# A change to a kernel

A Trainium2 kernel in raw Bass. Each change is traced through the code before it is run; then its result is given, and at the end why.

## The inputs

From the reference program:

~~~python
D_MODEL = 1024
BATCH = 1
SEQ = 1024
DEPTH = 1
MIX_WIDTH = D_MODEL
SB_HEADS = 8
SB_HEAD_DIM = 64
SB_WIDTH = SB_HEADS * SB_HEAD_DIM
SB_SCALE = SB_HEAD_DIM ** -0.5
MLA_HEADS = 4
QK_NOPE = 128
QK_ROPE = 64
V_DIM = 128
Q_LORA = 256
KV_LORA = 128
MLA_WIDTH = MLA_HEADS * V_DIM
MLA_SCALE = (QK_NOPE + QK_ROPE) ** -0.5
ROPE_BASE = 10000.0
IN_COLS = 3 * SB_WIDTH + Q_LORA + KV_LORA + QK_ROPE
D_FF = 4 * D_MODEL
BLOCK_Q = 128
NORM_EPS = 1e-6
_first_inputs = first_inputs
_narrow_inputs = first_inputs
DEPTH_2 = 2
BLOCK = 128
HEAD_DIM = 64
N_HEADS_FOX = 16
N_HEADS_DIL = 16
WIDTH_FOX = N_HEADS_FOX * HEAD_DIM
WIDTH_DIL = N_HEADS_DIL * HEAD_DIM
DIL_PATTERNS = ((128, 1), (512, 4), (2048, 16))
N_HEADS_RET = 4
RET_QK_DIM = 256
RET_V_DIM = 512
RET_CHUNK = 128
ROT_BASE = 10000.0
EPS = 1e-6
NEG = -1e30
N_EVEN = (DEPTH_2 + 1) // 2
N_ODD = DEPTH_2 // 2
EVEN_IN = 4 * WIDTH_FOX + N_HEADS_FOX + 4 * WIDTH_DIL
EVEN_MIX = WIDTH_FOX + WIDTH_DIL
f32 = jnp.float32
def setup_inputs(seed=0):
    out = dict(first_inputs(seed))
    for name, value in second_inputs(seed + 1).items():
        if name != "x":
            out[name + "_2"] = value
    return out
def setup_inputs(seed=0):
    import zlib
    import numpy as np
    out = dict(_drawn_inputs(seed))
    spreads = {}
    factors = {'even_norm_2': 8.0, 'even_b_f_2': 3.947, 'odd_norm_2': 64.0, 'final_norm_2': 7.38}
    for name, (base, spread) in spreads.items():
        noise = np.random.default_rng([zlib.crc32(name.encode()), seed]).standard_normal(out[name].shape)
        drawn = base * np.exp(spread * noise) if base else spread * noise
        out[name] = __import__('jax').numpy.asarray(drawn.astype(out[name].dtype))
    for name, factor in factors.items():
        out[name] = (out[name] * factor).astype(out[name].dtype)
    return out
~~~

## The kernel

This version passes the check below. Parts that the changes do not touch are left out, as marked.

~~~python
from contextlib import ExitStack
import numpy as np
import concourse.bass as bass
from concourse import mybir
ALU = mybir.AluOpType
ACT = mybir.ActivationFunctionType
F32 = mybir.dt.float32
FR = mybir.dt.float32r
BF16 = mybir.dt.bfloat16
I32 = mybir.dt.int32
P = 128
SEQ = 1024
D = 1024
KT = D // P
TT = SEQ // P
# ... lines 16 to 30 left out
RET_HEADS, RET_QK, RET_V = 4, 256, 512
# ... lines 32 to 39 left out
        self.sem = sem
        self.base = 0
    def at(self, v):
        return v + self.base
    def close(self, counts):
        self.base += counts
def shape_tables():
# ... lines 47 to 50 left out
    times = ((dist >= 0) & (dist <= 128)) * 1 + ((dist >= 0) & (dist <= 512) & (dist % 4 == 0)) * 1 \
# ... lines 52 to 65 left out
def program(nc, x, positions, attn_norm_g, w_in, q_a_norm_g, w_q_b, kv_a_norm_g, w_kv_b, sb_out_norm_g,
# ... lines 67 to 76 left out
    ps = top.enter_context(nc.psum_tensor("ps", [P, 8, HALF], F32))
# ... lines 78 to 100 left out
    dense_out = sem("dense_out")
    added = sem("added")
# ... lines 103 to 108 left out
    v_turned = sem("v_turned")
    v_out_act = sem("v_out_act")
    v_out_dve = sem("v_out_dve")
# ... lines 112 to 163 left out
    UH = sb0("u_hi", [P, KT, SEQ], FR)
    UL = sb0("u_lo", [P, KT, SEQ], FR)
    ident = sb0("ident", [P, P])
# ... lines 167 to 179 left out
    flat = lambda g: g.rearrange("a n -> (a n)")
    one = lambda g: g.rearrange("a k n -> (a k) n")
# ... lines 182 to 184 left out
    with nc.Block() as block:
# ... lines 186 to 198 left out
        def _(pool):
            nc.gpsimd.memset(ident[:], 0.0).then_inc(step_pool.sem, 1)
# ... lines 201 to 211 left out
            nc.gpsimd.tensor_copy(ident16[:], ident[:]).then_inc(step_pool.sem, 1)
# ... lines 213 to 237 left out
    def norm_stage(stage, segments, src=None, resident=None, dest=None, in_place=False, hi=None, lo=None, save=None,
                   ahead=None, opening=True, beside=None):
# ... lines 240 to 258 left out
        with block:
# ... lines 260 to 292 left out
            def _(act):
# ... lines 294 to 302 left out
                if turning:
                    for t in range(TT):
                        for g in range(ng):
                            n = ng * t + g
                            act.wait_ge(turned.sem, turned.at(n + 1))
                            nc.scalar.activation(hi[place(t, g)], banks(n), ACT.Copy).then_inc(hi_done.sem, 1)
            @block.vector
            def _(dve):
# ... lines 311 to 341 left out
                for t in range(TT):
                    if turning:
                        for g in range(ng):
                            n = ng * t + g
                            dve.wait_ge(hi_done.sem, hi_done.at(n + 1))
                            nc.vector.tensor_tensor(lo[place(t, g)], banks(n), hi[place(t, g)].bitcast(F32),
# ... lines 348 to 351 left out
            def _(pe):
                if ahead is not None:
                    w_open_pe(pe, ahead[0], opening)
                if turning:
                    for t in range(TT):
                        pe.wait_ge(normed.sem, normed.at(t + 1))
                        for g in range(ng):
# ... lines 359 to 361 left out
                            for c, k in enumerate(groups[g]):
                                last = nc.tensor.transpose(ps[:, n % 4, c * P:c * P + P],
                                                           xn[:, t % 2, k * P:k * P + P], ident[:])
# ... lines 365 to 378 left out
            lo_done.close(ng * TT)
        if dest is not None:
            for m in h_out:
# ... lines 382 to 388 stand in the diff
        W = sum(w for _, w, _ in segments)
        NK = W // P
        GROUPS = (range(0, TT // 2), range(TT // 2, TT))
        GT_ = TT // 2
        xt = resident if src is None else sb("x", [P, TT, W])
        NG = NK + len(more) * KT
        gain_rows = sb("gain_rows", [NG, P])
        gains = gain_cols if more else sb("gains", [P, NK])
        loads = ns + len(more)
# ... lines 398 to 400 left out
        scaled = sb("scaled", [P, TT, ns, P]) if diagonal is None else diagonal
# ... lines 402 to 405 left out
        def bank(n):
            return ps[:, n % 8, :]
# ... lines 408 to 411 left out
        with block:
            @block.sync
            def _(sp):
# ... lines 415 to 417 left out
                for i, g in enumerate(more):
# ... lines 419 to 425 left out
                if ahead is not None:
                    w, per, unit = ahead
# ... lines 428 to 433 left out
            def _(pool):
                if ahead is not None:
                    w, per, unit = ahead
# ... lines 437 to 440 left out
                if beside is not None:
                    beside(pool)
            @block.scalar
            def _(act):
# ... lines 445 to 464 left out
                nc.scalar.activation(gains[:], bank(7)[:, 0:NG], ACT.Copy).then_inc(gain_out.sem, 1)
# ... lines 466 to 468 left out
                for n in range(2 * NK):
                    act.wait_ge(turned.sem, turned.at(n + 1))
                    nc.scalar.activation(hi[place(n)], bank(n), ACT.Copy, scale=gains[:, n % NK:n % NK + 1])\
                        .then_inc(hi_done.sem, 1)
            @block.vector
            def _(dve):
# ... lines 475 to 507 left out
                def diagonals(g):
                    ss, v, ln, r, q = group_stat(g)
                    for i, t in enumerate(GROUPS[g]):
                        for s in range(ns):
                            last = nc.vector.tensor_scalar(scaled[:, t, s, :], ident[:], r[:, s, i:i + 1], None,
                                                           ALU.mult)
                        last.then_inc(normed.sem, 1)
                def lo_of(n):
                    k = n % NK
                    dve.wait_ge(hi_done.sem, hi_done.at(n + 1))
                    nc.vector.scalar_tensor_tensor(out=lo[place(n)], in0=bank(n), scalar=gains[:, k:k + 1],
                                                   in1=hi[place(n)].bitcast(F32), op0=ALU.mult, op1=ALU.subtract)\
# ... lines 520 to 528 left out
                        diagonals(1)
                    lo_of(n)
            @block.tensor
# ... lines 532 to 540 stand in the diff
                        pe.wait_ge(lo_done.sem, lo_done.at(n - 7))
                    for i, t in enumerate(GROUPS[g]):
                        if k == 0:
# ... lines 544 to 546 left out
                        last = nc.tensor.matmul(bank(n)[:, i * P:i * P + P], xt[:, t, k * P:k * P + P],
# ... lines 548 to 573 left out
    def turn_rows(pe, X, n):
# ... lines 575 to 577 left out
        for i, t in enumerate(TURN_GROUPS[g]):
            last = nc.tensor.transpose(turn_bank(n)[:, i * P:i * P + P], X[:, t, k * P:k * P + P], ident[:])
# ... lines 580 to 589 left out
    def turn_act(act, gain, twice=False):
# ... lines 591 to 596 left out
        for n in range(2 * KT):
# ... lines 598 to 603 left out
            nc.scalar.activation(UH[turn_place(n)], turn_bank(n), ACT.Copy, scale=gain_cols[:, k:k + 1])\
# ... lines 605 to 609 left out
    def turn_dve(dve, gain, twice=False):
        v, q = roots[:, 2, :], roots[:, 4, :]
        def lo_of(n):
            k = gain.start + n % KT
            dve.wait_ge(hi_done.sem, hi_done.at(n + 1))
            nc.vector.scalar_tensor_tensor(out=UL[turn_place(n)], in0=turn_bank(n), scalar=gain_cols[:, k:k + 1],
                                           in1=UH[turn_place(n)].bitcast(F32), op0=ALU.mult, op1=ALU.subtract)\
# ... lines 617 to 647 left out
        for t in range(TT):
            lo_of(KT + t)
            nc.vector.tensor_scalar(R[:, t * P:t * P + P], ident[:], ROOT[:, t:t + 1], None, ALU.mult)\
# ... lines 651 to 666 left out
    class Weights:
        def __init__(self, sb, slots, base=None):
# ... lines 669 to 671 left out
            hi = sb("w_hi", [P, slots - old, SEQ], FR)
            lo = sb("w_lo", [P, slots - old, SEQ], FR)
            self.raw, self.hi, self.lo = (Slots((parts.parts if base else []) + [t[:, s, :] for s in range(slots - old)])
                                          for parts, t in zip((base.raw, base.hi, base.lo) if base else (0, 0, 0),
                                                              (raw, hi, lo)))
    def w_load(sp, w, it, per, u, parts):
        sp.wait_ge(w_lo.sem, w_lo.at(it * per + u + 1))
        for dst, src in parts(w.raw[:, u % w.slots, :]):
# ... lines 680 to 682 left out
    def w_open_pe(pe, w, opening=True):
        pe.sem_inc(w_used.sem, w.slots - (1 if opening else 0))
# ... lines 685 to 688 left out
    def w_split(pool, w, it, per, u, loads=1, fresh=False, narrow=0):
# ... lines 690 to 695 left out
        raw, hi, lo = w.raw[:, s, :], w.hi[:, s, :], w.lo[:, s, :]
        if u < narrow:
            raw, hi, lo = apart(raw, RET_QK), together(hi, RET_QK), together(lo, RET_QK)
        nc.gpsimd.tensor_copy(hi, raw).then_inc(w_hi.sem, 1)
        pool.wait_ge(w_hi.sem, w_hi.at(it * per + u + 1))
        nc.gpsimd.tensor_tensor(lo, raw, hi.bitcast(F32), ALU.subtract).then_inc(w_lo.sem, 1)
    def w_arrived(pe, w, it, per, u):
        pe.wait_ge(w_lo.sem, w_lo.at(it * per + u + 1 + w.slots))
    def w_close(w, rounds, per, opening=True):
        w_lo.close(rounds * per + w.slots)
        w_used.close(rounds * per + w.slots - (1 if opening else 0))
# ... lines 707 to 709 left out
    def w_load_all(sp, w, rounds, per, unit, ahead):
        if not ahead:
# ... lines 712 to 721 left out
    def w_split_all(pool, w, rounds, per, ahead, narrow=0):
        if not ahead:
# ... lines 724 to 727 left out
            return
        with pool.Fori(0, rounds - 1) as it:
            for v in range(w.slots, w.slots + per):
# ... lines 731 to 736 stand in the diff
        if opens:
            ins.then_inc(w_used.sem, 1)
        nc.tensor.matmul(dst, lh, rl, start=False, stop=False)
        return nc.tensor.matmul(dst, ll, rh, start=False, stop=last)
    def w_tiles(w, u):
        s = u % w.slots
        return lambda k: (w.hi[:, s, k * P:k * P + P], w.lo[:, s, k * P:k * P + P])
    def dense_unit(w, u, dst, half, opens=False):
        tiles = w_tiles(w, u)
        for k in range(KT):
            last = product(dst, tiles(k), (UH[:, k, half * HALF:(half + 1) * HALF],
                                           UL[:, k, half * HALF:(half + 1) * HALF]), k == 0, k == KT - 1,
# ... lines 749 to 755 left out
    def out_unit(weight):
        rows = weight.rearrange("(k p) n -> p k n", p=P)
        return lambda it, u: lambda raw: [(raw.rearrange("p (k c) -> p k c", c=HALF),
                                           rows[:, 2 * u:2 * u + 2, bass.ds(it * HALF, HALF)])]
# ... lines 760 to 783 left out
    def stick_stage(stage, rounds, weight, bases, w):
# ... lines 785 to 787 left out
        ND = 2 * per
# ... lines 789 to 800 left out
        T = ps[:, 5, :]
        O = ps[:, 6, :]
        DENSE = ps[:, 7, :]
        CYCLES = 8
        NCY = CYCLES * rounds
        STEPS = 3 * CYCLES
# ... lines 807 to 846 left out
        with block:
# ... lines 848 to 853 left out
            def _(pool):
# ... lines 855 to 858 left out
                def split(p, u):
# ... lines 860 to 862 left out
                    pool.wait_ge(dense_done.sem, dense_done.at(ND * (p - 1) + 2 * u + 2))
                    pool.sem_inc(w_go.sem, 1)
                    nc.gpsimd.tensor_copy(w.hi[:, u, :], w.raw[:, u, :]).then_inc(w_hi.sem, 1)
# ... lines 866 to 869 left out
                def split_keys(p, hh):
# ... lines 871 to 874 left out
                    pool.wait_ge(dense_out.sem, dense_out.at(ND * p + 2))
# ... lines 876 to 896 left out
            def _(pe):
                def eighth(p, e, dst):
# ... lines 899 to 904 left out
                    for k in (2 * piece, 2 * piece + 1):
                        last = product(dst, tiles(k), (UH[:, k, at], UL[:, k, at]), k == 0, k == KT - 1)
                    if piece == 3:
                        last.then_inc(dense_done.sem, 1)
                def turn_v(p, g):
                    pe.wait_ge(dense_out.sem, dense_out.at(ND * p + ND))
                    if g:
                        pe.wait_ge(v_out_dve.sem, v_out_dve.at(2 * p + 1))
                    for c in range(4):
                        t = 4 * g + c
                        last = nc.tensor.transpose(DENSE[:, c * P:c * P + P], VN[:, t * P:t * P + P], ident[:])
# ... lines 916 to 934 left out
                def turn(h):
# ... lines 936 to 940 left out
                    for i, j in enumerate(js):
                        last = nc.tensor.transpose(T[:, i * P:i * P + P], probs_of(long, c)[:, j * P:j * P + P], ident[:])
                    last.then_inc(probs_turned.sem, 1)
                def weigh(h):
# ... lines 945 to 947 left out
                    if h % STEPS == 0:
# ... lines 949 to 956 left out
                for e in range(4 * ND):
                    eighth(0, e, ps[:, e // 4, :])
                pe.wait_ge(dense_out.sem, dense_out.at(ND))
                pe.wait_ge(step_pool.sem, step_pool.at(2))
                scores(LONG, 0)
# ... lines 962 to 968 stand in the diff
                    turn(h)
                    if k == 0 and exists(c + 2):
                        scores(LONG, c + 2)
                    if k == 2 and exists(c + 1):
# ... lines 973 to 978 stand in the diff
                            if e == 0:
                                pe.wait_ge(v_out_dve.sem, v_out_dve.at(2 * nxt))
                        eighth(nxt, e, DENSE)
                    if k == 1:
                        weigh(h - 1)
# ... lines 984 to 989 stand in the diff
                    u, half = n // 2, n % 2
                    if p and half == 0:
                        if u == 0:
# ... lines 993 to 997 left out
                    act.wait_ge(dense_done.sem, dense_done.at(ND * p + n + 1))
                    nc.scalar.activation(NEXT[u][:, half * HALF:(half + 1) * HALF], src, ACT.Copy,
                                         scale=SB_DIM ** -0.5 if u == 1 else 1.0).then_inc(dense_out.sem, 1)
                def split_of(p, hh, i):
# ... lines 1002 to 1005 left out
                    act.wait_ge(dense_out.sem, dense_out.at(ND * p + 2 + 2 * i))
# ... lines 1007 to 1024 left out
                def probs_out(h):
# ... lines 1026 to 1030 left out
                    nc.scalar.activation(PT[:, h % RING, 0:n], T[:, 0:n], ACT.Copy).then_inc(probs_out_act.sem, 1)
# ... lines 1032 to 1044 left out
                for n in range(ND):
# ... lines 1046 to 1056 left out
                for h in range(3 * NCY):
                    c, k = divmod(h, 3)
                    nxt = following(h)
                    s = h % STEPS
                    if nxt and s:
                        for e in eighths_at(h - 1):
                            if e % 4 == 3:
                                take_half(nxt, e // 4, DENSE)
# ... lines 1065 to 1078 left out
                    if s == 3 and h >= STEPS:
# ... lines 1080 to 1084 left out
            def _(dve):
# ... lines 1086 to 1091 left out
                def v_rows(p, g):
                    dve.wait_ge(v_turned.sem, v_turned.at(2 * p + g + 1))
                    nc.vector.tensor_copy(V[:, p % 2, 4 * g:4 * g + 4, :],
                                          DENSE.rearrange("p (t c) -> p t c", c=P)).then_inc(v_out_dve.sem, 1)
# ... lines 1096 to 1152 left out
    def even_stage(stage, kinds, rounds, weight, bases, b_f, w, after, X):
# ... lines 1154 to 1186 left out
        S = [ps[:, 0:2, :].rearrange("p b c -> p (b c)"), ps[:, 2:4, :].rearrange("p b c -> p (b c)")]
        T = [ps[:, 4, :], ps[:, 5, :]]
        O = ps[:, 6, :]
        HALF_BANK = (7, 1, 3, 7, 7, 1, 3, 7)
        ND = 8
# ... lines 1192 to 1228 left out
        with block:
# ... lines 1230 to 1265 left out
            def _(pool):
# ... lines 1267 to 1270 left out
                def split(pair, u):
                    s = u % w.slots
                    pool.wait_ge(w_raw[s].sem, w_raw[s].at((pair * 2 + u // 2 + 1) * 16))
                    pool.wait_ge(dense_done.sem, dense_done.at(ND * pair + 2 * u - 2))
                    pool.sem_inc(w_go.sem, 1)
                    nc.gpsimd.tensor_copy(w.hi[:, s, :], w.raw[:, s, :]).then_inc(w_hi.sem, 1)
# ... lines 1277 to 1286 left out
                def split_ahead(u):
                    pool.wait_ge(w_raw[u].sem, w_raw[u].at(total * 2 * 16 + 16))
                    pool.sem_inc(w_go.sem, 1)
                    nc.gpsimd.tensor_copy(w.hi[:, u, :], w.raw[:, u, :]).then_inc(w_hi.sem, 1)
# ... lines 1291 to 1293 left out
                def attend(kind, nxt, it, left):
                    if not nxt:
                        pool.wait_ge(dense_done.sem, dense_done.at(ND * total))
# ... lines 1297 to 1327 left out
            def _(pe):
                def pair_starts(pair, s):
                    return not (isinstance(pair, int) and NS * pair + s < 2)
                def eighth(pair, e, dst, turning=False):
# ... lines 1332 to 1337 left out
                    for k in (2 * piece, 2 * piece + 1):
                        if turning:
                            turn_arrived(pe, half, k)
                        last = product(dst, tiles(k), (UH[:, k, at], UL[:, k, at]), k == 0, k == KT - 1)
# ... lines 1342 to 1345 left out
                def turn_v(pair, g, bank):
                    if g == 0:
                        pe.wait_ge(dense_out.sem, dense_out.at(ND * pair + 6))
                    for c in range(4):
                        t = 4 * g + c
                        last = nc.tensor.transpose(bank[:, c * P:c * P + P], VN[:, t * P:t * P + P], ident[:])
                    last.then_inc(v_turned.sem, 1)
                def scores(kind, pair, g, i, more):
# ... lines 1354 to 1360 left out
                    if qt in (4, 5) and hh == 0:
                        pe.wait_ge(dense_out.sem, dense_out.at(ND * pair + {4: 6, 5: 7}[qt]))
                        if qt == 4:
                            pe.wait_ge(v_out_dve.sem, v_out_dve.at(2 * pair + 2))
                    if qt in (4, 5) and hh == 1 and more:
                        pe.wait_ge(dense_out.sem, dense_out.at(ND * (pair + 1) + {4: 2, 5: 3}[qt]))
# ... lines 1367 to 1377 left out
                def turn(pair, n, more):
                    g, j = steps[n]
                    if n == first[g] and more:
# ... lines 1381 to 1389 left out
                    for i, qt in enumerate(tiles_of(g)):
                        if qt >= j:
                            at = offs[g % 2][i] + j * P
                            last = nc.tensor.transpose(T[n % 2][:, i * P:i * P + P], PB[g % 2][:, at:at + P],
                                                       ident[:])
# ... lines 1395 to 1408 left out
                def attend(kind, nxt, it, left):
                    for n in range(NP):
# ... lines 1411 to 1423 left out
                        for e in eighths_at(n) if nxt else ():
                            half = e // 4
                            if e % 4 == 0:
                                if HALF_BANK[half] == 7:
                                    before = {0: 0, 3: 1, 4: 4, 7: 5}[half]
                                    pe.wait_ge(dense_out.sem, dense_out.at(ND * (it + 1) + before))
                                else:
# ... lines 1431 to 1436 stand in the diff
                    weigh(it, NP - 1)
                def forget():
                    pe.wait_ge(forget_w.sem, forget_w.at(2))
                    hi, lo = (f.rearrange("p b c -> p (b c)") for f in (f_hi, f_lo))
                    for half in range(2):
                        at = slice(half * HALF, (half + 1) * HALF)
                        for k in range(KT):
                            of = slice(k * P, (k + 1) * P)
                            last = product(ps[:, 6 + half, :], (hi[:, of], lo[:, of]), (UH[:, k, at], UL[:, k, at]),
# ... lines 1446 to 1450 left out
                for n in range(ND):
# ... lines 1452 to 1456 left out
                    if n >= 4:
                        pe.wait_ge(dense_out.sem, dense_out.at(n - 3))
                    for piece in range(4):
                        eighth(0, 4 * n + piece, ps[:, n % 4, :], n < 2)
                turn_v(0, 0, T[0])
                turn_v(0, 1, T[1])
                pe.wait_ge(dense_out.sem, dense_out.at(ND))
                pe.wait_ge(step_pool.sem, step_pool.at(2))
                for i in range(HALF_TILES):
# ... lines 1466 to 1471 stand in the diff
                def bias_in(pair, hh):
                    act.dma_start(bias[:, hh, :], NC[bass.ds(2 * pair + hh, 1), :].rearrange("a t -> (a t)")
                                  .partition_broadcast(P)).then_inc(bias_ready[hh].sem, 16)
# ... lines 1475 to 1478 left out
                def v_hi(pair, g, bank):
# ... lines 1480 to 1482 left out
                    rows = bank.rearrange("p (t c) -> p t c", c=P)
# ... lines 1484 to 1486 left out
                def gate(pair, i):
                    if i == 0:
                        act.wait_ge(dense_out.sem, dense_out.at(ND * pair + ND))
# ... lines 1490 to 1514 left out
                def probs_hi(pair, n):
# ... lines 1516 to 1519 left out
                    nc.scalar.activation(PTH[:, n % RING, c0:HALF], T[n % 2][:, c0:HALF], ACT.Copy)\
# ... lines 1521 to 1534 left out
                def attend(kind, nxt, it, left):
                    for n in range(NP):
# ... lines 1537 to 1556 left out
                        if n in SPLIT_ACT and nxt:
                            hh, i = SPLIT_ACT[n]
                            if i == 0:
                                act.wait_ge(scores_ready.sem, scores_ready.at(NS * it + TT * (hh + 1)))
                                act.wait_ge(dense_out.sem, dense_out.at(ND * (it + 1) + 2))
                            elif i == 1:
                                act.wait_ge(dense_out.sem, dense_out.at(ND * (it + 1) + 4))
# ... lines 1564 to 1580 left out
                for hh in range(2):
                    for i in range(3):
                        if hh == 0 and i == 0:
                            act.wait_ge(dense_out.sem, dense_out.at(4))
# ... lines 1585 to 1604 left out
            def _(dve):
                def take_half(pair, n, bank):
# ... lines 1607 to 1615 left out
                    dve.wait_ge(dense_done.sem, dense_done.at(ND * pair + n + 1))
                    nc.vector.scalar_tensor_tensor(out=NEXT[u][:, at], in0=ps[:, bank, :],
                                                   scalar=SB_DIM ** -0.5 if u == 0 else 1.0, in1=R[:, at],
                                                   op0=ALU.mult, op1=ALU.mult).then_inc(dense_out.sem, 1)
# ... lines 1620 to 1748 left out
                for n in range(6, ND):
                    take_half(0, n, n % 4)
                v_lo(0, 0, T[0])
                v_lo(0, 1, T[1])
# ... lines 1753 to 1771 left out
        dense_done.close(ND * total)
        dense_out.close(ND * total)
# ... lines 1774 to 1795 left out
    def low_stage(stage, weight, C, KR, RC, RS, kept, load_after):
# ... lines 1797 to 1820 left out
        with block:
# ... lines 1822 to 1832 left out
                w_open_pool(pool, w)
                for u in range(5):
                    w_split(pool, w, 0, 5, u, loads[u])
# ... lines 1836 to 1841 stand in the diff
                        n = 2 * u + half
                        if n >= 6:
                            pe.wait_ge(dense_out.sem, dense_out.at(n - 5))
                        dense_unit(w, u, ps[:, n % 6, :], half).then_inc(dense_done.sem, 1)
                pe.wait_ge(dense_out.sem, dense_out.at(6))
                for t in range(TT):
                    if t >= 2:
                        pe.wait_ge(hi_done.sem, hi_done.at(t - 1))
                    for u in range(3):
                        last = nc.tensor.transpose(ps[:, 6 + t % 2, u * P:u * P + P], CT[:, u, t * P:t * P + P],
                                                   ident[:])
                    last.then_inc(turned.sem, 1)
            @block.scalar
            def _(act):
# ... lines 1856 to 1859 left out
                for n in range(6):
                    u, half = n // 2, n % 2
                    act.wait_ge(dense_done.sem, dense_done.at(n + 1))
                    nc.scalar.activation(CT[:, u, half * HALF:half * HALF + HALF], ps[:, n % 6, :], ACT.Copy)\
                        .then_inc(dense_out.sem, 1)
# ... lines 1865 to 1921 left out
        dense_out.close(6)
# ... lines 1923 to 1927 left out
    def latent_weights(raw, WH, WL, XH, XL):
        QW = MLA_HEADS * (NOPE + ROPE)
        hr = ROPE // 2
        def load(sp):
            sp.dma_start(raw[:, 0:2 * QW].rearrange("p (k n) -> p k n", k=2),
                         one(w_q_b).rearrange("(k p) n -> p k n", p=P)).then_inc(table_in.sem, 16)
            sp.dma_start(raw[:, 2 * QW:], one(w_kv_b)).then_inc(table_in.sem, 16)
# ... lines 1935 to 1950 left out
    def heads_stage(stage, CH, CL, WH, WL, XH, XL, KR, RC, RS, QR, TR, QN, KN, QRP, KRH, KRL, V):
# ... lines 1952 to 1961 left out
        for it in range(2):
# ... lines 1963 to 1972 left out
        def wait_taken(engine, n):
# ... lines 1974 to 1976 left out
            else:
                engine.wait_ge(dense_out.sem, dense_out.at(PLAIN.index(n) + 1))
# ... lines 1979 to 1981 left out
        with block:
# ... lines 1983 to 2005 left out
            def _(act):
                nc.scalar.activation(KRH, KR[:], ACT.Copy).then_inc(split_hi.sem, 1)
                def take(n):
# ... lines 2009 to 2013 left out
                    nc.scalar.activation(dst, ps[:, n % BANKS, :], ACT.Copy).then_inc(dense_out.sem, 1)
# ... lines 2015 to 2058 left out
    def latent_stage(stage, QN, KN, QRP, KRH, KRL, V, rows, x, g_sb):
# ... lines 2060 to 2074 left out
        T = [ps[:, 3, :], ps[:, 4, :]]
        O = [ps[:, 5, :], ps[:, 6, :]]
        TURN = ps[:, 7, :]
        CYCLES = 4
# ... lines 2079 to 2112 left out
        with block:
# ... lines 2114 to 2225 left out
            def _(dve):
# ... lines 2227 to 2243 left out
                def probs_out(h):
# ... lines 2245 to 2249 left out
                    nc.vector.tensor_copy(PT[:, h % RING, 0:n], T[h % 2][:, 0:n]).then_inc(probs_out_dve.sem, 1)
# ... lines 2251 to 2325 left out
    def rows_hi(act, buffers, k):
        act.wait_ge(y_raw[k % 2].sem, y_raw[k % 2].at(16 * (k // 2 + 1)))
        nc.scalar.activation(UH[:, k, :], buffers[k % 2], ACT.Copy).then_inc(rows_hi_done.sem, 1)
    def rows_lo(engine, ops, buffers, k):
        engine.wait_ge(rows_hi_done.sem, rows_hi_done.at(k + 1))
        ops.tensor_tensor(UL[:, k, :], buffers[k % 2], UH[:, k, :].bitcast(F32), ALU.subtract)\
# ... lines 2332 to 2337 left out
    def split_following(pool, w, u, own, used, narrow=False):
# ... lines 2339 to 2344 left out
        raw, hi, lo = w.raw[:, u, :], w.hi[:, u, :], w.lo[:, u, :]
        if narrow:
            raw, hi, lo = apart(raw, RET_QK), together(hi, RET_QK), together(lo, RET_QK)
        nc.gpsimd.tensor_copy(hi, raw).then_inc(w_hi.sem, 1)
        pool.wait_ge(w_hi.sem, w_hi.at(own + u + 1))
        nc.gpsimd.tensor_tensor(lo, raw, hi.bitcast(F32), ALU.subtract).then_inc(w_lo.sem, 1)
    def out_stage(stage, ktiles, weight, residual, X, from_dram, w, ahead, before_loads=None, squared=False, save=None,
# ... lines 2352 to 2362 left out
        def y(k):
            return (UH[:, k, :], UL[:, k, :]) if k < KT else (MH[:, k - KT, :], ML[:, k - KT, :])
        block = nc.Block()
        with block:
            @block.sync
            def _(sp):
                if first_gain is not None:
                    sp.dma_start(first_gains[:], first_gain.partition_broadcast(P)).then_inc(gain_in.sem, 16)
                w_load_all(sp, w, 2, per, out_unit(weight), ahead)
# ... lines 2372 to 2376 left out
                if save is not None:
                    rows = save.rearrange("(t p) d -> p t d", p=P)
                    for i in range(4):
                        sp.wait_ge(added.sem, added.at(2 * TT + 2 * i + 2))
                        sp.dma_start(rows[:, 2 * i:2 * i + 2, :], X[:, 2 * i:2 * i + 2, :]).then_inc(saved.sem, 16)
            @block.gpsimd
            def _(pool):
                w_split_all(pool, w, 2, per, ahead)
# ... lines 2385 to 2388 left out
            def _(pe):
                if not ahead:
                    w_open_pe(pe, w)
                for it in range(2):
                    for u in range(per):
                        w_arrived(pe, w, it, per, u)
                        for kk in range(2):
# ... lines 2396 to 2399 left out
                            rhs = (w.hi[:, s, kk * HALF:(kk + 1) * HALF], w.lo[:, s, kk * HALF:(kk + 1) * HALF])
                            for t in range(TT):
                                if k == 0:
                                    pe.wait_ge(added.sem, added.at(TT * it + t + 1))
                                yh, yl = y(k)
                                last = product(ps[:, t, :], (yh[:, t * P:t * P + P], yl[:, t * P:t * P + P]), rhs,
# ... lines 2406 to 2411 stand in the diff
                    if k >= READY + 2:
                        act.wait_ge(lo_done.sem, lo_done.at(k - READY - 1))
                    act.dma_start(yraw[:, k % 2, :], YT[k, :, :]).then_inc(y_raw[k % 2].sem, 16)
# ... lines 2415 to 2425 left out
                for m in range(2 * TT if squared else 0):
                    half, t = divmod(m, TT)
                    act.wait_ge(added.sem, added.at(TT + m + 1))
# ... lines 2429 to 2433 left out
            def _(dve):
                dve.sem_inc(added.sem, TT)
# ... lines 2436 to 2448 left out
                with dve.Fori(0, 2) as it:
                    for t in range(TT):
# ... lines 2451 to 2453 left out
                        nc.vector.tensor_tensor(x_at, ps[:, t, :], x_at, ALU.add).then_inc(added.sem, 1)
        w_close(w, 2, per)
        dense_done.close(2 * TT)
        added.close(3 * TT)
# ... lines 2458 to 2470 left out
    def mlp_stage(stage, up, down, h, w, few, save, first_gain, following):
# ... lines 2472 to 2476 left out
        XH = sb("hid_hi", [P, GT_, SEQ], FR)
        XL = sb("hid_lo", [P, GT_, SEQ], FR)
# ... lines 2479 to 2486 left out
        with block:
            @block.sync
            def _(sp):
# ... lines 2490 to 2499 left out
                for i in range(4):
                    sp.wait_ge(added.sem, added.at(4 + 16 * (rounds - 1) + TT + 2 * i + 2))
                    sp.dma_start(rows[:, 2 * i:2 * i + 2, :], h[:, 2 * i:2 * i + 2, :]).then_inc(saved.sem, 16)
            @block.gpsimd
            def _(pool):
# ... lines 2505 to 2511 left out
                for u in range(few.slots):
# ... lines 2513 to 2515 left out
                    nc.gpsimd.tensor_copy(w.hi[:, u, :], w.raw[:, u, :]).then_inc(w_hi.sem, 1)
                    pool.wait_ge(w_hi.sem, w_hi.at(total + u + 1))
                    nc.gpsimd.tensor_tensor(w.lo[:, u, :], w.raw[:, u, :], w.hi[:, u, :].bitcast(F32),
                                            ALU.subtract).then_inc(w_lo.sem, 1)
            @block.tensor
            def _(pe):
# ... lines 2522 to 2524 left out
                for it in range(rounds):
                    for u in range(GT_):
                        w_arrived(pe, w, it, per, u)
                        for half in range(2):
# ... lines 2529 to 2533 left out
                            else:
                                tiles = w_tiles(w, 0)
                                at = slice(half * HALF, (half + 1) * HALF)
                                for k in range(KT):
                                    turn_arrived(pe, half, k)
                                    last = product(ps[:, n, :], tiles(k), (UH[:, k, at], UL[:, k, at]), k == 0,
# ... lines 2540 to 2545 left out
                    for half in range(2):
                        first = GT_ + 2 * half
                        for t0 in range(0, TT, 4):
                            for k in range(GT_):
# ... lines 2550 to 2555 left out
                                for t in range(t0, t0 + 4):
                                    if k == 0:
                                        pe.wait_ge(added.sem, added.at(16 * it + half * TT + t + 1))
                                    at = slice((k % 2) * HALF, (k % 2 + 1) * HALF)
                                    opens = (t == 0 and k == 0) or (t == TT - 4 and k == 2)
                                    last = product(ps[:, 4 + t % 4, :],
                                                   (XH[:, k, t * P:t * P + P], XL[:, k, t * P:t * P + P]),
# ... lines 2563 to 2568 stand in the diff
                act.wait_ge(gain_in.sem, gain_in.at(16))
                nc.scalar.activation(first_gains[:], first_gains[:], ACT.Square).then_inc(gain_out.sem, 1)
                with act.Fori(0, rounds) as it:
# ... lines 2572 to 2576 left out
                for m in range(2 * TT):
                    half, t = divmod(m, TT)
                    act.wait_ge(added.sem, added.at(4 + 16 * (rounds - 1) + m + 1))
# ... lines 2580 to 2584 left out
            def _(dve):
# ... lines 2586 to 2599 left out
                def one_round(it, ends):
# ... lines 2601 to 2611 left out
                    for half in range(2):
                        for t in range(TT):
# ... lines 2614 to 2616 left out
                            nc.vector.tensor_tensor(v, ps[:, 4 + t % 4, :], v, ALU.add).then_inc(added.sem, 1)
                            if ends and half * TT + t >= RING:
                                scaled_square(half * TT + t - RING)
                dve.sem_inc(added.sem, 4)
# ... lines 2621 to 2634 left out
        added.close(4 + 16 * rounds)
# ... lines 2636 to 2641 left out
    def retention_stage(stage, weight, w, after, X):
# ... lines 2643 to 2662 left out
        S = [ps[:, 0:2, :].rearrange("p b c -> p (b c)"), ps[:, 2:4, :].rearrange("p b c -> p (b c)")]
        block = nc.Block()
        with block:
# ... lines 2666 to 2677 left out
            def _(pool):
# ... lines 2679 to 2684 left out
                for u in range(w.slots):
                    pool.wait_ge(w_raw[u].sem, w_raw[u].at(RET_HEADS * per // w.slots * 16 + 16))
                    pool.sem_inc(w_go.sem, 1)
                    nc.gpsimd.tensor_copy(w.hi[:, u, :], w.raw[:, u, :]).then_inc(w_hi.sem, 1)
# ... lines 2689 to 2694 left out
            def _(pe):
                def narrow(it, u):
                    w_arrived(pe, w, it, per, u)
                    s, a = u % w.slots, u % 2
                    for parity in range(2):
                        for half in range(2):
                            dst = ps[:, 4 * (u // 2) + 2 * parity + half, :]
                            at = slice(half * HALF, half * HALF + HALF)
                            for kk in range(4):
                                k = 4 * a + kk
                                wc = slice(kk * RET_QK + parity * P, kk * RET_QK + parity * P + P)
                                last = product(dst, (w.hi[:, s, wc], w.lo[:, s, wc]), (UH[:, k, at], UL[:, k, at]),
# ... lines 2707 to 2709 left out
                def narrow_turning():
                    w_arrived(pe, w, 0, per, 0)
                    for half in range(2):
                        for parity in range(2):
                            at = slice(half * HALF, half * HALF + HALF)
                            for k in range(4):
                                turn_arrived(pe, half, k)
                                wc = slice(k * RET_QK + parity * P, k * RET_QK + parity * P + P)
                                product(ps[:, 2 * parity + half, :], (w.hi[:, 0, wc], w.lo[:, 0, wc]),
                                        (UH[:, k, at], UL[:, k, at]), k == 0, False,
# ... lines 2720 to 2727 left out
                for it in range(RET_HEADS):
# ... lines 2729 to 2734 left out
                    def values(u):
                        w_arrived(pe, w, it, per, u)
                        s = u % w.slots
                        for kk in range(2):
                            k = 2 * (u - 4) + kk
                            rhs = (w.hi[:, s, kk * RET_V:(kk + 1) * RET_V], w.lo[:, s, kk * RET_V:(kk + 1) * RET_V])
                            for t in TOKENS:
# ... lines 2742 to 2744 left out
                                last = product(ps[:, t, :], (UH[:, k, at], UL[:, k, at]), rhs, k == 0, k == KT - 1,
# ... lines 2746 to 2748 left out
                    def wide(u):
                        w_arrived(pe, w, it, per, u)
                        for half in range(2):
                            n = 2 * (u - 8) + half
                            pe.wait_ge(dense_out.sem, dense_out.at(8 * it + TOKENS.index(n) + 1))
# ... lines 2754 to 2770 left out
                    def turn_y(i):
# ... lines 2772 to 2774 left out
                        for c in range(NV):
                            last = nc.tensor.transpose(ps[:, 4 + i % 2, c * P:c * P + P],
                                                       YN[:, i % 2, c * P:c * P + P], ident[:])
# ... lines 2778 to 2780 left out
                    for i in range(TT):
# ... lines 2782 to 2791 left out
                        if i + 2 < TT:
                            scores(i + 2)
                        if i >= 1:
# ... lines 2795 to 2801 stand in the diff
                turn_act(act, GAIN_ODD)
                for it in range(RET_HEADS):
                    act.dma_start(DEC[:], tables["decay"][bass.ds(it, 1), :, :].rearrange("a p c -> (a p) c"))\
                        .then_inc(table_in.sem, 16)
                    for i, t in enumerate(TOKENS):
                        act.wait_ge(dense_done.sem, dense_done.at(24 * it + 8 + i + 1))
                        nc.scalar.activation(V[:, t, :], ps[:, t, :], ACT.Copy, scale=ROOT[:, t:t + 1])\
                            .then_inc(dense_out.sem, 1)
# ... lines 2810 to 2931 left out
        dense_out.close(8 * R_)
# ... lines 2933 to 2947 left out
        ctx = ExitStack()
        return ctx, Weights(allocator(ctx, stage), slots, base)
    bases = [SB_WIDTH, 0, 2 * SB_WIDTH]
# ... lines 2951 to 2957 stand in the diff
    residual = ExitStack()
    X = residual.enter_context(nc.sbuf_tensor("residual_1", [P, TT, D], F32))
    C = X[:, 0:3, :].rearrange("p a b -> p (a b)").rearrange("p (t c) -> p t c", t=TT)
    RC, RS, QR, TR = (X[:, i, :] for i in range(3, 7))
    raw = X[:, 5:8, :].rearrange("p a b -> p (a b)")[:, 0:LATENT_COLS]
    WH, WL = (U[:, 0:3, :].rearrange("p a b -> p (a b)")[:, 0:LATENT_COLS] for U in (UH, UL))
    XH, XL = (U[:, 3, :].rearrange("p (i j k c) -> p i j k c", i=2, j=2, k=2) for U in (UH, UL))
    QRP = UH[:, KT // 2:, :]
    KRH, KRL = UL[:, 4, :], UL[:, 5, :]
# ... lines 2967 to 2969 left out
    load_raw, split_raw = latent_weights(raw, WH, WL, XH, XL)
    low_stage("low", one(w_in), C, KR, RC, RS, w, load_raw)
    QN = sbm("qn", [P, MLA_HEADS, SEQ])
    KN = sbm("kn", [P, MLA_HEADS, SEQ])
# ... lines 2974 to 2987 stand in the diff
    held.close()
    even_stage("even", ["fox", "dil"], PAIRS, one(even_w_in), even_bases, even_b_f.rearrange("a n -> n a"), w,
               out_unit(one(even_w_out)), X)
# ... lines 2991 to 2993 left out
    out_stage("we", 2 * PAIRS, one(even_w_out), H, X, True, w, True, rows_are_stored, squared=True, save=H,
              first_gain=final_norm_g, following=ret_unit(one(odd_w_in)), narrow=True)
    retention_stage("ret", one(odd_w_in), w, out_unit(one(odd_w_out)), X)
    out_stage("wr", 2 * PAIRS, one(odd_w_out), H, X, True, w, True, rows_are_stored)
# ... lines 2998 to 3001 left out
_INS = ["x", "positions", "attn_norm_g", "w_in", "q_a_norm_g", "w_q_b", "kv_a_norm_g", "w_kv_b", "sb_out_norm_g",
        "mla_out_norm_g", "w_o", "mlp_norm_g", "w_up", "w_down", "final_norm_g", "even_norm_2", "even_w_in_2",
# ... lines 3004 to 3019 left out
~~~

## The check

Each version is built for the chip and then run in the instruction-level simulator with its race detector on. The run must end, and the outputs must be finite and agree with the reference within bounds. A version can fail by a data race, a semaphore race, a deadlock, NaN or inf, wrong values, a read of memory that it has not written, or a refusal by the build. The simulator fills memory that was never written with NaN and refuses most reads of bytes that still belong to an earlier tile.

## Change 1, to the kernel above

~~~diff
--- before.py
+++ after.py
@@ -382,7 +382,7 @@
                 m.close(16 * (TT // 2))
         ctx.close()
     def turn_norm_stage(stage, segments, hi, lo, src=None, resident=None, save=None, ahead=None, opening=True,
-                        beside=None, diagonal=None, more=()):
+                        beside=None, diagonal=None, more=(), idle=(0, 0)):
         ctx = ExitStack()
         sb = allocator(ctx, stage)
         ns = len(segments)
@@ -532,9 +532,11 @@
             def _(pe):
                 if ahead is not None:
                     w_open_pe(pe, ahead[0], opening)
+                turn_ident(bank(7)[:, 0:P], idle[0])
                 pe.wait_ge(gain_in.sem, gain_in.at(16 * loads))
                 nc.tensor.transpose(bank(7)[:, 0:NG], gain_rows[:], ident[0:NG, 0:NG]).then_inc(gain_turned.sem, 1)
                 pe.wait_ge(gain_out.sem, gain_out.at(1))
+                turn_ident(bank(7)[:, 0:P], idle[1])
                 for n in range(2 * NK):
                     g, k = divmod(n, NK)
                     if n >= 8:
@@ -731,6 +733,9 @@
                 w_split(pool, w, it if v < per else it + 1, per, v % per, narrow=narrow)
         for u in range(w.slots, per):
             w_split(pool, w, rounds - 1, per, u, narrow=narrow)
+    def turn_ident(dst, times):
+        for _ in range(times):
+            nc.tensor.transpose(dst, ident[:], ident[:])
     def product(dst, lhs, rhs, first, last, opens=False):
         (lh, ll), (rh, rl) = lhs, rhs
         ins = nc.tensor.matmul(dst, lh, rh, start=first, stop=False)
@@ -962,7 +967,9 @@
                 scores(LONG, 1)
                 scores(SHORT, 0)
                 turn_v(0, 0)
+                turn_ident(T[:, 0:P], 34)
                 turn_v(0, 1)
+                turn_ident(T[:, 0:P], 14)
                 for h in range(3 * NCY):
                     c, k = divmod(h, 3)
                     nxt = following(h)
@@ -973,6 +980,8 @@
                         scores(SHORT, c + 1)
                     if h and k != 1:
                         weigh(h - 1)
+                    if not nxt and h % STEPS:
+                        turn_ident(DENSE[:, 0:P], 6)
                     for e in eighths_at(h) if nxt else ():
                         if e % 4 == 0:
                             pe.wait_ge(dense_out.sem, dense_out.at(ND * nxt + e // 4))
@@ -984,6 +993,7 @@
                     if nxt and h % STEPS >= STEPS - 2:
                         turn_v(nxt, h % STEPS - (STEPS - 2))
                 weigh(3 * NCY - 1)
+                turn_ident(DENSE[:, 0:P], 12)
             @block.scalar
             def _(act):
                 def take_half(p, n, src):
@@ -1431,6 +1441,10 @@
                                     taken = {1: 7, 2: 8, 5: 15, 6: 16}[half]
                                     pe.wait_ge(scores_taken.sem, scores_taken.at(NS * it + taken))
                             eighth(it + 1, e, ps[:, HALF_BANK[half], :])
+                        if not nxt and n >= 4:
+                            if n == 4:
+                                pe.wait_ge(dense_out.sem, dense_out.at(ND * it + ND))
+                            turn_ident(ps[:, 7, 0:P], 5)
                         if n >= 2:
                             weigh(it, n - 2)
                     weigh(it, NP - 2)
@@ -1466,6 +1480,7 @@
                     scores(kinds[0], 0, 0, i, True)
                 each_pair(pe, attend, True)
                 w_open_pe(pe, w)
+                turn_ident(ps[:, 7, 0:P], 8)
             @block.scalar
             def _(act):
                 act.dma_start(dilated[:], tables["dilated"]).then_inc(gain_in.sem, 16)
@@ -1836,6 +1851,7 @@
             @block.tensor
             def _(pe):
                 w_open_pe(pe, w, opening=False)
+                turn_ident(ps[:, 7, 0:P], 70)
                 for u in range(5):
                     w_arrived(pe, w, 0, 5, u)
                     for half in range(2):
@@ -2406,6 +2422,8 @@
                                                k == 0, k == ktiles - 1, kk == 0 and t == 0)
                                 if k == ktiles - 1:
                                     last.then_inc(dense_done.sem, 1)
+                pe.wait_ge(added.sem, added.at(2 * TT + 1))
+                turn_ident(ps[:, 0, 0:P], 9)
             @block.scalar
             def _(act):
                 def y_load(k):
@@ -2563,6 +2581,7 @@
                                                    (w.hi[:, s, at], w.lo[:, s, at]), k == 0, k == GT_ - 1, opens)
                                     if k == GT_ - 1:
                                         last.then_inc(pv_done.sem, 1)
+                turn_ident(ps[:, 0, 0:P], 34)
             @block.scalar
             def _(act):
                 turn_act(act, GAIN_MLP)
@@ -2795,7 +2814,10 @@
                             turn_y(i - 1)
                     if it + 1 < RET_HEADS:
                         narrow(it + 1, 0)
+                    else:
+                        turn_ident(ps[:, 0, 0:P], 20)
                     turn_y(TT - 1)
+                turn_ident(ps[:, 0, 0:P], 10)
                 w_open_pe(pe, w)
             @block.scalar
             def _(act):
@@ -2951,7 +2973,7 @@
     even_bases = [[i * WIDTH for i in range(4)], [DIL_BASE + i * WIDTH for i in range(4)]]
     held, w = weights_for("sb", 3)
     turn_norm_stage("n1", [(0, D, flat(attn_norm_g))], src=x2, hi=UH, lo=UL, ahead=(w, 3, pair_unit(one(w_in), bases)),
-               opening=False, more=(flat(mlp_norm_g), final_norm_g, flat(even_norm), flat(odd_norm)))
+               opening=False, idle=(0, 50), more=(flat(mlp_norm_g), final_norm_g, flat(even_norm), flat(odd_norm)))
     stick_stage("sb", SB_HEADS // 2, one(w_in), bases, w)
     held.close()
     kept, w = weights_for("kept", 2)
@@ -2974,14 +2996,14 @@
     V = sbm("v", [P, TT, MLA_HEADS * V_DIM])
     with nc.sbuf_tensor("c_hi", [P, 3, SEQ], FR) as CH, nc.sbuf_tensor("c_lo", [P, 3, SEQ], FR) as CL:
         turn_norm_stage("nc", [(0, Q_LORA, flat(q_a_norm_g)), (Q_LORA, KV_LORA, flat(kv_a_norm_g))], resident=C,
-                   hi=CH, lo=CL, beside=split_raw,
+                   hi=CH, lo=CL, beside=split_raw, idle=(10, 55),
                         diagonal=V[:, :, 0:2 * P].rearrange("p t (s c) -> p t s c", c=P))
         step_pool.close(2)
         heads_stage("heads", CH, CL, WH, WL, XH, XL, KR, RC, RS, QR, TR[:, 0:HALF], QN, KN, QRP, KRH, KRL, V)
     latent_stage("mla", QN, KN, QRP, KRH, KRL, V, X[:, :, SB_WIDTH:], X[:, :, 0:SB_WIDTH], flat(sb_out_norm_g))
     mla.close()
     turn_norm_stage("no", [(0, SB_WIDTH, flat(mla_out_norm_g))], resident=X[:, :, SB_WIDTH:],
-                    hi=UH[:, KT // 2:, :], lo=UL[:, KT // 2:, :], ahead=(w, KT // 2, out_unit(one(w_o))))
+                    hi=UH[:, KT // 2:, :], lo=UL[:, KT // 2:, :], ahead=(w, KT // 2, out_unit(one(w_o))), idle=(10, 14))
     out_stage("wo", KT, one(w_o), x2, X, False, w, True, squared=True, following=mlp_unit(one(w_up), one(w_down)))
     held, w4 = weights_for("mlp", 4, w)
     mlp_stage("mlp", one(w_up), one(w_down), X, w4, w, H, final_norm_g, pair_unit(one(even_w_in), even_bases[0]))
~~~

### Trace

1. Hunks in order.
- `turn_norm_stage` gains `idle=(0, 0)`; signature only.
- Its PE block: `turn_ident(bank(7)[:, 0:P], idle[0])` before the `gain_in` wait, and `idle[1]` more after the `gain_out` wait. PSUM bank 7, `ident`.
- New helper `turn_ident(dst, times)`: transposes of `ident` into `dst`, with no increment.
- `stick_stage` prologue: 34 and 14 transposes into `T` (bank 5).
- `stick_stage` loop: 6 into `DENSE` (bank 7) per step when `not nxt and h % STEPS`.
- `stick_stage` end: 12 into `DENSE`.
- `even_stage`: in the pair without a successor, for n >= 4, 5 into bank 7, with a wait on `dense_out` at n == 4.
- `even_stage` end: 8 into bank 7.
- `low_stage`: 70 into bank 7 at the start.
- `out_stage`: a wait `added.at(2 * TT + 1)`, then 9 into bank 0.
- `mlp_stage` end: 34 into bank 0.
- `retention_stage`: 20 into bank 0 in the last head before `turn_y(TT - 1)`, 10 at the end.
- Calls: idle (0,50) for n1, (10,55) for nc, (10,14) for no.

2. Helper legality. `ident = sb0("ident", [P, P])` is SBUF at the allocator's default type, and `ps` is F32 in PSUM. The existing `nc.tensor.transpose(T[:, i * P:i * P + P], ..., ident[:])` has the same destination form. Output is 128 fp32 columns, 512 bytes, inside one 2 KiB bank. The name is defined in `program` before the first stage call. `ident` is made by Pool in an earlier block, beginning with `nc.gpsimd.memset(ident[:], 0.0)`. The n1 gain transpose already reads it with only a `gain_in` wait in between, so its bytes must be there by then. In n1 `idle[0]` is 0, so no earlier read is added.

3. Accumulation bits. The Trainium skill's PSUM page says a first-flag write clears bits over the whole bank × quadrants, so a filler inside an open group in the same bank would break its sum. Is any group open? Norm stages: bank 7 before n = 0, none. Stick: `O` is bank 6, fillers use 5 and 7. Even: `O` is bank 6, filler 7. Low, out, mlp and retention fillers stand before or after complete groups. Every later group starts with `start=first` true. This closes.

4. Norm stages. The first fillers write bank 7, then `transpose(bank(7)[:, 0:NG], gain_rows...)` overwrites it; TensorE matmuls complete in program order. ACT reads `bank(7)[:, 0:NG]` only after `gain_turned`, whose single increment sits on the gain transpose, not on a filler. In n1 NG = 8 + 4*8 = 40. The second fillers follow `pe.wait_ge(gain_out.sem, gain_out.at(1))`, and `gain_out` is incremented by that ACT read. Bank 7 is next used at n = 7 (n1, NK = 8), by PE; nc stops at n = 5, no (NK = 4) reaches n = 7. Other bank 7 readers before the turned groups are not visible, and the gain transpose would meet them too.

5. Stick prologue. With ND = 6, `eighth(0, e, ps[:, e // 4, :])` fills banks 0 to 5. `dense_out.at(ND)` = 6 is awaited before `scores(LONG, 0)`, so ACT has taken bank 5. Nothing printed writes T before `turn(0)`. Its reader `probs_out(0)` waits on `probs_turned`, raised after the fillers in PE order. Both calls close here.

6. Stick last round. rounds = 4, NCY = 32, h = 0..95, STEPS = 24. Taking `following` as empty for the last round, fillers run at h = 73..95. Who last reads `DENSE`? `turn_v(3, 0)` runs at h = 70 and `turn_v(3, 1)` at h = 71. DVE's `v_rows(3, 1)` copies the whole bank and raises `v_out_dve` to 8. Does PE wait for 8 before h = 73's filler? At h = 73, k = 1, so `if h and k != 1: weigh(h - 1)` is skipped; the filler comes next and only then `weigh(72)`, whose `h % STEPS == 0` branch is a likely place for the V wait. That wait would be too late for the first filler.

7. Other orderings before h = 73's filler. h = 72 is excluded by `h % STEPS`. PE then runs `turn(72)`, `scores(LONG, 26)`, `weigh(71)` and `turn(73)`, and each turn needs its probabilities. If DVE makes any part of step 73's probabilities after `v_rows(3, 1)` in its own order, the copy is finished first, since the skill gives VectorE a strict FIFO and a held `DRAIN` between ops. The placement of `v_rows` in the DVE loop, and the waits at the head of `turn`, are left out. The exclusion of s = 0 fits a copy made at DVE's step 72. So step 6 leaves a possible race, not a demonstrated one.

8. At h = 74, `weigh(73)` comes before the filler, and `weigh(72)` has already passed. The middle trip h = 84 has no writer or reader of bank 7 beside the fillers, as no eighths run without `nxt`. At h = 95 the same. The closing 12 follow `weigh(95)`. The earlier ACT reads of dense halves are covered by `turn_v(3, 0)`, which waits `dense_out.at(6*3 + 6)` = 24.

9. Even stage. `HALF_BANK = (7, 1, 3, 7, 7, 1, 3, 7)`: half 7 of pair `it` lies in bank 7 and its taking brings `dense_out` to 8*it + 8. The new wait at n == 4 is exactly `ND * it + ND`. Could it hang? The eighths of pair `it` were all issued by PE during the preceding attend, and `gate(pair, 0)` in ACT awaits the same count, so it is reachable. Could V's transposes use bank 7? The `bank` for later pairs is left out; `scores` waits `v_out_dve.at(2 * pair + 2)` only ahead of qt = 4, whose S buffer is by alternation banks 0 and 1, which points to V sharing those banks. `forget` uses bank 7 once, before the pairs. The final 8 follow all of it.

10. Low stage. 70 fillers in bank 7 come before any use; dense results use `n % 6`, and `ps[:, 6 + t % 2, ...]` takes bank 7 at t = 1, later on the same engine. `w_open_pe` stays ahead of them, so Pool is not held up.

11. Out stage. DVE opens `added` at TT = 8, adds 8 in the first trip (16), and the second trip's t = 0 gives 17 = `2 * TT + 1`. That add is the last printed read of bank 0. The total is 24 = `added.close(3 * TT)`, so the wait is reachable and stays in the stage. Only DVE's increments meet it. The fillers touch bank 0 while DVE reads banks 1 to 7: no shared bank. The ACT squares' destination is left out, but in the first half every bank is being refilled by PE, which speaks against PSUM scratch.

12. MLP stage. Down products use banks `4 + t % 4`; bank 0 belongs to the up results. The last down group consumes every `XH[:, k, ...]` and `XL`, which are made from those results, so their readers precede. The trailing DVE adds read banks 4 to 7 only. Where the squares ring lives is left out.

13. Retention. In heads 0 to 2 this place runs `narrow(it + 1, 0)`, whose destinations are banks 0 to 3, with no wait printed between `w_arrived` and the product. The `else` filler writes bank 0 in head 3 at the same point, after the same scores and turns, so the protection that bank 0 needs is already required there. `turn_y` uses banks 4 and 5. The last 10 add no reader or writer beyond the first 20.

14. Weighing. No count changes: the helper increments nothing, and both new waits are reachable. SBUF does not grow. The riskiest new access is h = 73's write to `DENSE` against DVE's copy of V; the only visible closing path is `turn(73)`'s dependence on the probabilities, partly out of sight. Next come PSUM scratch in the squares and the V bank in even. The fillers sit with care at points where their bank was freed, so a pass is forecast, with a PSUM race as the main alternative.

Verdict before the run: it passes the check (chance of passing: 77 in 100).

### Result

The version failed with a data race.

~~~text
PsumBankConflict: PSUM bank conflict (core 0): PE WRITE(ps) and the earlier DVE READ(ps) both use PSUM bank 7, partitions 0-31, and nothing orders them: the earlier instruction is DVE instruction #207 and engine PE is only synchronized with DVE instructions through #206.
Prior Instruction I-4005 : DVE TensorCopy wait:S[v_turned]>=8 out=[dt.float32@sb_v_set+1536:[[2048, 128], [1, 512]]] in=[dt.float32@ps_set+3584:[[4096, 128], [1, 512]]]  update:S[v_out_dve]++1
Current Instruction I-2202 :  PE Matmult out=[dt.float32@ps_set+3584:[[4096, 128], [1, 128]]] in=[dt.float32@all_ident_set:[[128, 128], [1, 128]], dt.float32@all_ident_set:[[128, 128], [1, 128]]] start_tensor_calc=True stop_tensor_calc=True is_transpose=True tile_size=(128, 128) tile_position=(0, 0) 
~~~

## Trying a fix

Step 6 names it: the h = 73 filler is the PE WRITE to bank 7, and DVE #207, `v_rows(3, 1)` waiting on v_turned >= 8, is the unfinished READ. PE knows DVE only through #206. PE needs v_out_dve at `2 * rounds` before that filler.

~~~diff
--- before.py
+++ after.py
@@ -982,4 +982,6 @@
                         weigh(h - 1)
                     if not nxt and h % STEPS:
+                        if h % STEPS == 1:
+                            pe.wait_ge(v_out_dve.sem, v_out_dve.at(2 * rounds))
                         turn_ident(DENSE[:, 0:P], 6)
                     for e in eighths_at(h) if nxt else ():
~~~

The wait for 8 puts the last copy out of `DENSE` before every filler of the final round. A deadlock is unlikely: PE has already observed #206, and #207 waits on v_turned, which PE raised at h = 71. No count changes. The remaining risk is a second bank conflict in a later stage, above all even, mlp or nc, where some readers of the filler banks are left out. Chance of passing: 85 in 100.

The patched version passed the check.

The pass confirms that a wait for the last copy, ahead of the h = 73 filler, orders the pair and neither deadlocks nor uncovers a second fault. The patch cures the fault, and all fillers stay; what goes is the chance to run the h = 73 ones during that copy. `following` and the DVE loop around `v_rows` are left out, and the message gives no h; that the filler is the one of h = 73 is read from the printed conditions. No other printed place shows the slip. The patched version was not run on a chip, and the other hunks were not tested alone.

## Why change 1 failed

PSUM must be ordered by bank and quadrant, as the Trainium skill's PSUM page has it: a TensorE write meeting a VectorE read there raises `PSUM_COLLISION` and mostly gives the reader wrong data. Whether the two overlap on a chip is not run. Before the change, the last round's PE code shows no write to `DENSE` after `turn_v(3, 1)`, so the copy had nothing there to meet.

The trace in hindsight. Steps 6 and 7 found the pair. Step 7 then let it go on a supposition, that some part of step 73's probabilities might follow the copy on DVE, and read the `h % STEPS` exclusion as fitting it. The run refutes that: none of the waits PE had passed reached the copy. Step 14 kept a PSUM race as the main alternative, yet forecast a pass because the fillers sit "at points where their bank was freed"; at h = 73 that is false.

The printed code leaned the other way. In earlier rounds the first new write of `DENSE` is guarded by its own `pe.wait_ge(v_out_dve.sem, v_out_dve.at(2 * nxt))` at `e == 0`. With nxt = 4 that count would be 8, the one the filler needed and the patched version waits for.

Step 7 also cited `DRAIN` as showing the copy finished. The Trainium skill's VectorE page warns that it is not a data-visibility fence.

To carry over. When filler writes to a PSUM bank are added, the first of them must be ordered behind the last access that another engine makes to the same bank and quadrants, by any wait that covers that access. On a branch that skips the normal producer, the wait that the producer made is skipped too, so look for what replaces it.
